# MLP stage: the last block's residual and layer norm moved into the weight staging buffers and spread over four engines

A Trainium2 kernel in raw Bass, reviewed for correctness before it was run.

## The reference

~~~python
import math
import jax
import jax.numpy as jnp
from jax import lax
import numpy as np
D_MODEL = 1024
BATCH = 1
SEQ = 2048
DEPTH = 1
DEC_BATCH = 1
DEC_SEQ = 32
PAST_LEN = 512
CHUNK = 64
N_META = 16
META_PAD = CHUNK - N_META
DN_HEADS = 8
DN_DK = 64
DN_DV = 64
DN_QK = DN_HEADS * DN_DK
DN_V = DN_HEADS * DN_DV
CONV_W = 4
CONV_CH = 2 * DN_QK + DN_V
SWA_HEADS = 8
SWA_KV = 2
SWA_G = SWA_HEADS // SWA_KV
SWA_HD = 64
WINDOW = 128
WIN_CHUNKS = WINDOW // CHUNK
N_BUCKETS = 32
MAX_DIST = 128
D_FF = 4 * D_MODEL
MIX_WIDTH = DN_V + SWA_HEADS * SWA_HD
OFF_Z = CONV_CH
OFF_A = OFF_Z + DN_V
OFF_B = OFF_A + DN_HEADS
OFF_SQ = OFF_B + DN_HEADS
OFF_SK = OFF_SQ + SWA_HEADS * SWA_HD
OFF_SV = OFF_SK + SWA_KV * SWA_HD
PROJ_WIDTH = OFF_SV + SWA_KV * SWA_HD
DEEP_ALPHA = (2 * DEPTH) ** 0.25
DEEP_BETA = (8 * DEPTH) ** -0.25
LN_EPS = 1e-5
NORM_EPS = 1e-6
kernel_name = 'hybrid_deltanet_swa_streaming_step'
def layer_norm(x, g, b):
    xf = x.astype(jnp.float32)
    mu = jnp.mean(xf, -1, keepdims=True)
    var = jnp.mean(jnp.square(xf - mu), -1, keepdims=True)
    return ((xf - mu) * lax.rsqrt(var + LN_EPS) * g.astype(jnp.float32) + b.astype(jnp.float32)).astype(x.dtype)
def l2_normalize(x):
    return x * lax.rsqrt(jnp.sum(jnp.square(x), -1, keepdims=True) + NORM_EPS)
def t5_bucket(rel):
    half = N_BUCKETS // 2
    max_exact = half // 2
    n = jnp.abs(rel)
    large = max_exact + (jnp.log(jnp.maximum(n, 1).astype(jnp.float32) / max_exact)
                         / math.log(MAX_DIST / max_exact) * (half - max_exact)).astype(jnp.int32)
    large = jnp.minimum(large, half - 1)
    return jnp.where(rel > 0, half, 0) + jnp.where(n < max_exact, n, large)
def rel_bias(table, n_q, n_k, key_offset):
    rel = (jnp.arange(n_k)[None, :] - key_offset) - jnp.arange(n_q)[:, None]
    b = table.astype(jnp.float32)[t5_bucket(rel)]
    return b.reshape(n_q, n_k, SWA_KV, SWA_G).transpose(2, 3, 0, 1)
def short_conv(x, buf, w):
    L = x.shape[1]
    xp = jnp.concatenate([buf.astype(x.dtype), x], axis=1)
    y = sum(xp[:, j:j + L] * w[j] for j in range(CONV_W))
    return jax.nn.silu(y), xp[:, -(CONV_W - 1):]
def gated_delta_rule(q, k, v, g, beta, S0, chunk):
    B, L, H, DK = q.shape
    DV = v.shape[-1]
    n = L // chunk
    def blk(t):
        return jnp.moveaxis(t.reshape((B, n, chunk, H) + t.shape[3:]), 3, 1)
    q, k, v, g, beta = blk(q), blk(k), blk(v), blk(g), blk(beta)
    G = jnp.cumsum(g, axis=-1)
    idx = jnp.arange(chunk)
    causal = idx[:, None] >= idx[None, :]
    strict = idx[:, None] > idx[None, :]
    decay = jnp.exp(jnp.where(causal, G[..., :, None] - G[..., None, :], -jnp.inf))
    kk = jnp.einsum('bhnid,bhnjd->bhnij', k, k)
    A = jnp.where(strict, beta[..., :, None] * kk * decay, 0.0)
    T = A + jnp.eye(chunk, dtype=A.dtype)
    W = lax.linalg.triangular_solve(T, (beta * jnp.exp(G))[..., None] * k,
                                    left_side=True, lower=True, unit_diagonal=True)
    U = lax.linalg.triangular_solve(T, beta[..., None] * v,
                                    left_side=True, lower=True, unit_diagonal=True)
    qk = jnp.einsum('bhnid,bhnjd->bhnij', q, k) * decay
    q_dec = q * jnp.exp(G)[..., None]
    k_dec = k * jnp.exp(G[..., -1:] - G)[..., None]
    g_tot = jnp.exp(G[..., -1])
    def step(S, xs):
        W_c, U_c, qk_c, qd_c, kd_c, gt_c = xs
        u = U_c - jnp.einsum('bhck,bhkv->bhcv', W_c, S)
        o = jnp.einsum('bhck,bhkv->bhcv', qd_c, S) + jnp.einsum('bhij,bhjv->bhiv', qk_c, u)
        S = gt_c[..., None, None] * S + jnp.einsum('bhck,bhcv->bhkv', kd_c, u)
        return S, o
    xs = tuple(jnp.moveaxis(t, 2, 0) for t in (W, U, qk, q_dec, k_dec, g_tot))
    S, o = lax.scan(step, S0, xs)
    o = jnp.moveaxis(jnp.moveaxis(o, 0, 2), 1, 3).reshape(B, L, H, DV)
    return o, S
def deltanet_mixer(proj, conv_buf, S0, w_conv, a_log, dt_bias, norm_w, front_pad, chunk):
    B, L, _ = proj.shape
    f32 = jnp.float32
    qkv, conv_state = short_conv(proj[..., :CONV_CH], conv_buf, w_conv)
    qkv = qkv.astype(f32)
    q = l2_normalize(qkv[..., :DN_QK].reshape(B, L, DN_HEADS, DN_DK)) * DN_DK ** -0.5
    k = l2_normalize(qkv[..., DN_QK:2 * DN_QK].reshape(B, L, DN_HEADS, DN_DK))
    v = qkv[..., 2 * DN_QK:].reshape(B, L, DN_HEADS, DN_DV)
    a = proj[..., OFF_A:OFF_B].astype(f32)
    b = proj[..., OFF_B:OFF_SQ].astype(f32)
    g = -jnp.exp(a_log.astype(f32)) * jax.nn.softplus(a + dt_bias.astype(f32))
    beta = jax.nn.sigmoid(b)
    def pad(t):
        return jnp.pad(t, ((0, 0), (front_pad, 0)) + ((0, 0),) * (t.ndim - 2))
    o, S = gated_delta_rule(pad(q), pad(k), pad(v), pad(g), pad(beta), S0.astype(f32), chunk)
    o = o[:, front_pad:]
    z = proj[..., OFF_Z:OFF_A].astype(f32).reshape(B, L, DN_HEADS, DN_DV)
    o = o * lax.rsqrt(jnp.mean(jnp.square(o), -1, keepdims=True) + NORM_EPS) \
        * norm_w.astype(f32) * jax.nn.silu(z)
    return o.reshape(B, L, DN_V).astype(proj.dtype), conv_state, S.astype(S0.dtype)
def sink_attention(q, k, v, bias, key_valid, sinks):
    s = jnp.einsum('bnqhgd,bnshd->bnhgqs', q, k).astype(jnp.float32) * SWA_HD ** -0.5 + bias
    s = jnp.where(key_valid[None, :, None, None, None, :], s, -jnp.inf)
    sink = jnp.broadcast_to(sinks.astype(jnp.float32).reshape(SWA_KV, SWA_G)[None, None, :, :, None, None],
                            s.shape[:-1] + (1,))
    p = jax.nn.softmax(jnp.concatenate([s, sink], axis=-1), axis=-1)[..., :-1]
    return jnp.einsum('bnhgqs,bnshd->bnqhgd', p.astype(v.dtype), v)
def swa_prompt(proj, bias, key_valid, sinks):
    B, Lr, _ = proj.shape
    L = Lr + META_PAD
    n = L // CHUNK
    span = WIN_CHUNKS * CHUNK
    q = jnp.pad(proj[..., OFF_SQ:OFF_SK], ((0, 0), (META_PAD, 0), (0, 0)))
    q = q.reshape(B, n, CHUNK, SWA_KV, SWA_G, SWA_HD)
    k = proj[..., OFF_SK:OFF_SV].reshape(B, Lr, SWA_KV, SWA_HD)
    v = proj[..., OFF_SV:PROJ_WIDTH].reshape(B, Lr, SWA_KV, SWA_HD)
    pads = ((0, 0), (META_PAD + span, 0), (0, 0), (0, 0))
    kp, vp = jnp.pad(k, pads), jnp.pad(v, pads)
    kb = jnp.concatenate([kp[:, j * CHUNK:j * CHUNK + L].reshape(B, n, CHUNK, SWA_KV, SWA_HD)
                          for j in range(WIN_CHUNKS + 1)], axis=2)
    vb = jnp.concatenate([vp[:, j * CHUNK:j * CHUNK + L].reshape(B, n, CHUNK, SWA_KV, SWA_HD)
                          for j in range(WIN_CHUNKS + 1)], axis=2)
    o = sink_attention(q, kb, vb, bias, key_valid, sinks).reshape(B, L, SWA_HEADS * SWA_HD)
    return o[:, META_PAD:], k[:, -WINDOW:], v[:, -WINDOW:]
def swa_sample(proj, cache_k, cache_v, bias, sinks):
    B, D, _ = proj.shape
    q = proj[..., OFF_SQ:OFF_SK].reshape(B, 1, D, SWA_KV, SWA_G, SWA_HD)
    k = proj[..., OFF_SK:OFF_SV].reshape(B, D, SWA_KV, SWA_HD)
    v = proj[..., OFF_SV:PROJ_WIDTH].reshape(B, D, SWA_KV, SWA_HD)
    kb = jnp.concatenate([cache_k.astype(k.dtype), k], axis=1)[:, None]
    vb = jnp.concatenate([cache_v.astype(v.dtype), v], axis=1)[:, None]
    valid = jnp.ones((1, kb.shape[2]), bool)
    o = sink_attention(q, kb, vb, bias, valid, sinks)
    return o.reshape(B, D, SWA_HEADS * SWA_HD), k, v
def post_sublayers(h, mix, w_o, ln1_g, ln1_b, w_ff1, w_ff2, ln2_g, ln2_b):
    h = layer_norm(DEEP_ALPHA * h + mix @ w_o, ln1_g, ln1_b)
    f = jnp.square(jax.nn.relu(h @ w_ff1)) @ w_ff2
    return layer_norm(DEEP_ALPHA * h + f, ln2_g, ln2_b)
def setup_inputs(seed: int = 0) -> dict:
    key = jax.random.key(seed)
    ks = jax.random.split(key, 24)
    f32 = jnp.float32
    def nrm(k, shape, s):
        return jax.random.normal(k, shape, f32) * s
    cache_len = min(WINDOW, PAST_LEN)
    dt = jnp.exp(jax.random.uniform(ks[10], (DEPTH, DN_HEADS), f32, math.log(1e-3), math.log(1e-1)))
    return {
        'x_prompt': nrm(ks[0], (BATCH, SEQ, D_MODEL), 1.0),
        'x_sample': nrm(ks[1], (DEC_BATCH, DEC_SEQ, D_MODEL), 1.0),
        'state_delta': nrm(ks[2], (DEPTH, DEC_BATCH, DN_HEADS, DN_DK, DN_DV), 0.125),
        'state_conv': nrm(ks[3], (DEPTH, DEC_BATCH, CONV_W - 1, CONV_CH), 1.0),
        'cache_swa_k': nrm(ks[4], (DEPTH, DEC_BATCH, cache_len, SWA_KV, SWA_HD), 1.0),
        'cache_swa_v': nrm(ks[5], (DEPTH, DEC_BATCH, cache_len, SWA_KV, SWA_HD), 1.0),
        'meta_tokens': nrm(ks[6], (N_META, D_MODEL), 1.0),
        'ln_in_g': 1.0 + nrm(ks[7], (D_MODEL,), 0.02),
        'ln_in_b': nrm(ks[8], (D_MODEL,), 0.02),
        'w_in': nrm(ks[9], (DEPTH, D_MODEL, PROJ_WIDTH), D_MODEL ** -0.5),
        'w_conv': nrm(ks[11], (DEPTH, CONV_W, CONV_CH), CONV_W ** -0.5),
        'dn_a_log': jnp.log(jax.random.uniform(ks[12], (DEPTH, DN_HEADS), f32, 1.0, 16.0)),
        'dn_dt_bias': dt + jnp.log(-jnp.expm1(-dt)),
        'dn_norm': 1.0 + nrm(ks[13], (DEPTH, DN_DV), 0.02),
        'swa_sinks': nrm(ks[14], (DEPTH, SWA_HEADS), 0.5),
        'rel_bias_table': nrm(ks[15], (N_BUCKETS, SWA_HEADS), 0.5),
        'w_o': nrm(ks[16], (DEPTH, MIX_WIDTH, D_MODEL), MIX_WIDTH ** -0.5 * DEEP_BETA),
        'ln1_g': 1.0 + nrm(ks[17], (DEPTH, D_MODEL), 0.02),
        'ln1_b': nrm(ks[18], (DEPTH, D_MODEL), 0.02),
        'w_ff1': nrm(ks[19], (DEPTH, D_MODEL, D_FF), D_MODEL ** -0.5),
        'w_ff2': nrm(ks[20], (DEPTH, D_FF, D_MODEL), D_FF ** -0.5 * DEEP_BETA),
        'ln2_g': 1.0 + nrm(ks[21], (DEPTH, D_MODEL), 0.02),
        'ln2_b': nrm(ks[22], (DEPTH, D_MODEL), 0.02),
    }
def reference(x_prompt, x_sample, state_delta, state_conv, cache_swa_k, cache_swa_v,
              meta_tokens, ln_in_g, ln_in_b, w_in, w_conv, dn_a_log, dn_dt_bias, dn_norm,
              swa_sinks, rel_bias_table, w_o, ln1_g, ln1_b, w_ff1, w_ff2, ln2_g, ln2_b):
    B = x_prompt.shape[0]
    D = x_sample.shape[1]
    Wc = cache_swa_k.shape[2]
    span = WIN_CHUNKS * CHUNK
    meta = jnp.broadcast_to(meta_tokens.astype(x_prompt.dtype)[None], (B, N_META, D_MODEL))
    hp = layer_norm(jnp.concatenate([meta, x_prompt], axis=1), ln_in_g, ln_in_b)
    hs = layer_norm(x_sample, ln_in_g, ln_in_b)
    n_blk = (hp.shape[1] + META_PAD) // CHUNK
    key_idx = jnp.arange(n_blk)[:, None] * CHUNK + jnp.arange(span + CHUNK)[None, :] - span
    prompt_key_valid = key_idx >= META_PAD
    bias_prompt = rel_bias(rel_bias_table, CHUNK, span + CHUNK, span)
    bias_sample = rel_bias(rel_bias_table, D, Wc + D, Wc)
    zero_conv = jnp.zeros((B, CONV_W - 1, CONV_CH), state_conv.dtype)
    zero_S = jnp.zeros((B, DN_HEADS, DN_DK, DN_DV), state_delta.dtype)
    p_S, p_conv, p_k, p_v, s_S, s_conv, s_k, s_v = [], [], [], [], [], [], [], []
    for l in range(DEPTH):
        proj = hp @ w_in[l]
        dn_o, conv_new, S_new = deltanet_mixer(proj, zero_conv, zero_S, w_conv[l], dn_a_log[l],
                                               dn_dt_bias[l], dn_norm[l], META_PAD, CHUNK)
        sw_o, k_rows, v_rows = swa_prompt(proj, bias_prompt, prompt_key_valid, swa_sinks[l])
        hp = post_sublayers(hp, jnp.concatenate([dn_o, sw_o], axis=-1), w_o[l],
                            ln1_g[l], ln1_b[l], w_ff1[l], w_ff2[l], ln2_g[l], ln2_b[l])
        p_S.append(S_new); p_conv.append(conv_new); p_k.append(k_rows); p_v.append(v_rows)
        proj = hs @ w_in[l]
        dn_o, conv_new, S_new = deltanet_mixer(proj, state_conv[l], state_delta[l], w_conv[l], dn_a_log[l],
                                               dn_dt_bias[l], dn_norm[l], 0, D)
        sw_o, k_rows, v_rows = swa_sample(proj, cache_swa_k[l], cache_swa_v[l], bias_sample, swa_sinks[l])
        hs = post_sublayers(hs, jnp.concatenate([dn_o, sw_o], axis=-1), w_o[l],
                            ln1_g[l], ln1_b[l], w_ff1[l], w_ff2[l], ln2_g[l], ln2_b[l])
        s_S.append(S_new); s_conv.append(conv_new); s_k.append(k_rows); s_v.append(v_rows)
    y_prompt = hp[:, N_META:]
    y_sample = hs
    return (y_prompt, y_sample, jnp.stack(p_S), jnp.stack(p_conv), jnp.stack(p_k), jnp.stack(p_v),
            jnp.stack(s_S), jnp.stack(s_conv), jnp.stack(s_k), jnp.stack(s_v))
_drawn_inputs = setup_inputs
def setup_inputs(seed=0):
    import zlib
    import numpy as np
    out = dict(_drawn_inputs(seed))
    spreads = {}
    factors = {'meta_tokens': 4.355,
     'dn_norm': 23.134,
     'swa_sinks': 200.0,
     'rel_bias_table': 9.404,
     'ln1_g': 2.746,
     'ln1_b': 2.782,
     'ln2_g': 21.007,
     'ln2_b': 21.484,
     'cache_swa_k': 5.482,
     'cache_swa_v': 4.147}
    for name, (base, spread) in spreads.items():
        noise = np.random.default_rng([zlib.crc32(name.encode()), seed]).standard_normal(out[name].shape)
        drawn = base * np.exp(spread * noise) if base else spread * noise
        out[name] = jnp.asarray(drawn.astype(out[name].dtype))
    for name, factor in factors.items():
        out[name] = (out[name] * factor).astype(out[name].dtype)
    return out
~~~

## The kernel before

This version passed the check below.

Parts that the change does not touch are left out, as marked.

~~~python
from contextlib import ExitStack
import numpy as np
import concourse.bass as bass
import concourse.mybir as mybir
F32 = mybir.dt.float32
F32R = mybir.dt.float32r
ALU = mybir.AluOpType
ACT = mybir.ActivationFunctionType
AX = mybir.AxisListType
P = 128
D_MODEL = 1024
KT = D_MODEL // P
SEQ, N_META, DEC = 2048, 16, 32
TILES = 18
FRAME = TILES * P
FRONT = P - N_META
REAL = N_META + SEQ + DEC
SAMPLE0 = FRONT + N_META + SEQ
HEADS, HD = 8, 64
CONV_W = 4
CONV_UNITS, Z_UNIT, SQ_UNIT, SK_UNIT, SV_UNIT, AB_UNIT = 12, 12, 16, 20, 21, 22
UNITS = 23
FF = 4 * D_MODEL
FT = FF // P
WINDOW = 128
OUT_ROWS = SEQ + DEC
BLOCK = 416
BLOCKS = OUT_ROWS // BLOCK
LN_TILE = BLOCK // 4
N_BUCKETS, MAX_DIST = 32, 128
ALPHA = 2 ** 0.25
LN_EPS, NORM_EPS = 1e-5, 1e-6
MASKED = -1e30
LEVELS = (2, 4, 8, 16, 32)
CHUNK, SPAN = 64, 256
SKEW = 513
HIDING = (0, 1, TILES - 1)
REL = SPAN + P - 1
# ... lines 39 to 61 left out
class Memory:
    def __init__(self, nc, ctx, stage):
        self.nc, self.ctx, self.stage, self.sems = nc, ctx, stage, []
    def sb(self, name, shape, dt=F32):
        return self.ctx.enter_context(self.nc.sbuf_tensor(f"{self.stage}_{name}", shape, dt))
    def ps(self, name, shape=(P, 512)):
        return self.ctx.enter_context(self.nc.psum_tensor(f"{self.stage}_{name}", list(shape), F32))
    def sem(self, name):
        self.sems.append(self.ctx.enter_context(self.nc.semaphore(f"{self.stage}_{name}")))
# ... lines 71 to 83 left out
def project_stage(nc, io):
    with ExitStack() as ctx:
        m = Memory(nc, ctx, "a")
        NB = 420
        NBLK = [(n, min(NB, REAL - n)) for n in range(0, REAL, NB)]
        HIST = CONV_W - 1
        PRE = HIST + N_META + SEQ + HIST + DEC
        SRC_S = HIST + N_META + SEQ
# ... lines 92 to 110 left out
        HB = len(NBLK)
        CHUNK_COLS = 2 * P
        CHUNKS = REAL // CHUNK_COLS
        REST = REAL - CHUNKS * CHUNK_COLS
# ... lines 115 to 320 left out
        GATE_STEPS = 6
# ... lines 322 to 540 left out
def mix_stage(nc, io):
    with ExitStack() as ctx:
# ... lines 543 to 616 left out
        CONST_DMAS = 9
        LOADS = 7
        L = len(LEVELS)
        DELTA, ATTENTION = range(0, 4), range(4, 8)
# ... lines 621 to 952 left out
        def _(dve):
# ... lines 954 to 972 left out
            def front(t):
# ... lines 974 to 976 left out
                dve.wait_ge(s["gates_copied"], by(t, 1))
                dve.tensor_scalar(neg_beta[:, p, :], gate[:, HEADS:2 * HEADS], -1.0, None, ALU.mult).then_inc(s["beta_done"], 1)
                dve.wait_ge(s["cum_full"], by(t, 1))
                dve.tensor_copy(cum[:, 0, :], one2[:, 0:HEADS]).then_inc(s["cum_copied"], 1)
                dve.tensor_copy(cum_row[:, :], one2[0:HEADS, P:2 * P]).then_inc(s["cum_copied"], 1)
                dve.wait_ge(s["cum_copied"], by(t, 3, 2))
                dve.tensor_scalar(cum[:, 1, :], cum[:, 0, :], -1.0, None, ALU.mult).then_inc(s["cum_copied"], 1)
                for g in range(2):
                    hs = slice(4 * g, 4 * g + 4)
                    dve.wait_ge(s["gb_full"], by(t, 2, g + 1))
                    dve.tensor_tensor(decay[:, hs, :], heads4(inv[g]), per_head(future, 4), ALU.add).then_inc(s["em_done"], 1)
                    at_end = heads4(inv[g])[:, :, P - 1]
                    dve.tensor_tensor(ends[:, 0, hs], at_end, cum[:, 0, hs], ALU.subtract).then_inc(s["em_done"], 1)
                    dve.tensor_copy(ends[:, 1, hs], at_end).then_inc(s["em_done"], 1)
                for g in range(2):
                    dve.wait_ge(s["rnorm_done"], by(t, 2, g + 1))
                    dve.tensor_tensor(hat[:, p, 4 * g:4 * g + 4, :], qkv[:, 4 * g:4 * g + 4, :], at[:, 4 * g:4 * g + 4, :],
                                      ALU.mult).then_inc(s["hat_done"], 1)
                if t.reaches(2):
                    residual(t.plus(-2))
                for g in range(2):
# ... lines 998 to 1004 left out
                    dve.wait_ge(s["at_done"], by(t, 2, g + 1))
                    dve.tensor_tensor(work[:, hs, :], at[:, hs, :], per_head(first_off, 4), ALU.mult).then_inc(s["n_first"], 1)
                    dve.wait_ge(s["n_first"], by(t, 2, g + 1))
                    dve.tensor_tensor(nn[:, p, hs, :], per_head(ident, 4), work[:, hs, :], ALU.subtract).then_inc(s["n_init"], 1)
                dve.wait_ge(s["qk_full"], by(t, 1))
                dve.tensor_tensor(qk[:, p, :, :], heads4(wide2), decay[:, :, :], ALU.mult).then_inc(s["qk_scaled"], 1)
                dve.wait_ge(s["kv_turned"], by(t, 2, 1))
                dve.wait_ge(s["gate_exps"], by(t, 4))
                for g in range(2):
                    hs = slice(4 * g, 4 * g + 4)
                    dve.tensor_tensor(kd[:, p, hs, :], turned_heads(0, g), across(e_left[:, hs], HD), ALU.mult).then_inc(s["kd_done"], 1)
                if t.reaches(1):
                    dve.wait_ge(s["pt_full"], by(t.plus(-1), 2))
# ... lines 1018 to 1020 left out
                for j, ps in ((0, wide1), (1, wide2)):
                    dve.wait_ge(s["scored"], by(t, 2, j + 1))
                    hs = slice(4 * j, 4 * j + 4)
                    dve.scalar_tensor_tensor(probs[:, hs, :], heads4(ps, SPAN), HD ** -0.5,
                                             bias[:, hs, :], ALU.mult, ALU.add).then_inc(s["s_biased"], 1)
            def hide(number):
                dve.wait_ge(s["hidden_in"], 16 * number + 16)
                dve.tensor_tensor(probs[:, :, :], probs[:, :, :], per_head(key_mask[:, :], HEADS), ALU.add).then_inc(s["hidden_done"], 1)
                dve.wait_ge(s["hidden_done"], number + 1)
            def maxima(t):
# ... lines 1031 to 1038 left out
                dve.wait_ge(s["soft_steps"], by(t, 4, 2))
                dve.tensor_scalar(soft[:, 2, :], soft[:, 1, :], -1.0, None, ALU.mult).then_inc(s["soft_steps"], 1)
                dve.tensor_tensor(soft[:, 3, :], sinks[:, :], soft[:, 1, :], ALU.subtract).then_inc(s["soft_steps"], 1)
            def level(t, l, fill_a, fill_b, fill_c=None):
                for g in range(2):
                    dve.wait_ge(s["r_full"], by(t, 2 * L, 2 * l + g + 1))
                    dve.tensor_tensor(work[:, 4 * g:4 * g + 4, :], heads4(inv[g]), per_head(level_mask[l], 4),
                                      ALU.mult).then_inc(s["r_masked"], 1)
                fill_a()
                for g in range(2):
                    dve.wait_ge(s["x_full"], by(t, 2 * L, 2 * l + g + 1))
                    now = odd_blocks(nn[:, t.parity, 4 * g:4 * g + 4, :], l)
                    dve.tensor_tensor(now, now, odd_blocks(heads4(inv[g]), l), ALU.subtract).then_inc(s["n_done"], 1)
                fill_b()
                if fill_c:
                    fill_c()
            def last_level(t):
# ... lines 1056 to 1059 left out
                for g in range(2):
                    hs = slice(4 * g, 4 * g + 4)
                    dve.wait_ge(s["x_end"], by(t, 2, g + 1))
                    dve.tensor_scalar(nn[0:64, t.parity, hs, 64:P], inv[g][0:64, 0:256].rearrange("p (h c) -> p h c", c=64),
                                      -1.0, None, ALU.mult).then_inc(s["n_final"], 1)
            def residue(t, g):
                ps, hs = (one1, one2)[g], slice(4 * g, 4 * g + 4)
                dve.wait_ge(s["ks_full"], by(t, 2, g + 1))
                eg = across(e_cum[:, t.parity, hs], HD)
                dve.tensor_tensor(rn[:, hs, :], heads4(ps, HD)[:, 0:4, :], eg, ALU.mult).then_inc(s["rn_first"], 1)
                dve.tensor_tensor(o[:, hs, :], heads4(ps, HD)[:, 4:8, :], eg, ALU.mult).then_inc(s["qs_scaled"], 1)
                dve.wait_ge(s["rn_first"], by(t, 2, g + 1))
                dve.tensor_tensor(rn[:, hs, :], rn[:, hs, :], v[:, t.parity, hs, :], ALU.subtract).then_inc(s["rn_done"], 1)
            def residue0(t):
                residue(t, 0)
            def residue1(t):
                residue(t, 1)
            def update(t):
                dve.wait_ge(s["y_full"], by(t, 1))
                dve.wait_ge(s["beta_done"], by(t, 1))
                dve.tensor_tensor(u[:, :, :], heads4(one1, HD), across(neg_beta[:, t.parity, :], HD), ALU.mult).then_inc(s["u_done"], 1)
                dve.tensor_tensor(state[:, :, :], state[:, :, :], across(e_end[:, t.parity, :], HD), ALU.mult).then_inc(s["s_scaled"], 1)
            def new_output(t):
                dve.wait_ge(s["oin_full"], by(t, 1))
                dve.wait_ge(s["qs_scaled"], by(t, 2))
                dve.tensor_tensor(o[:, :, :], o[:, :, :], heads4(one2, HD), ALU.add).then_inc(s["o_done"], 1)
            def new_state(t):
                dve.wait_ge(s["snew_full"], by(t, 1))
                dve.wait_ge(s["s_scaled"], by(t, 1))
                dve.tensor_tensor(state[:, :, :], state[:, :, :], one1[:, 0:4 * HD].rearrange("p (a c) -> p a c", c=HD),
                                  ALU.add).then_inc(s["state_done"], 1)
            def sum_squares(t):
                dve.wait_ge(s["o_squared"], by(t, 1))
                dve.tensor_reduce(o_sum[:, 0, :], o_sq[:, :, :], AX.X, ALU.add).then_inc(s["o_summed"], 1)
            def normalise_o(t):
                dve.wait_ge(s["o_rstd"], by(t, 1))
                for g in range(2):
                    out = o_sq[:, :, :].rearrange("p (j g) c -> p g j c", g=2)[:, g, :, :]
                    dve.tensor_tensor(out, o[:, 4 * g:4 * g + 4, :], across(o_sum[:, 1, 4 * g:4 * g + 4], HD),
                                      ALU.mult).then_inc(s["on_done"], 1)
            def gate_o(t):
                dve.wait_ge(s["ont_full"], by(t, 1))
                dve.wait_ge(s["late_in"], by(t, 32))
                if t.reaches(1):
                    dve.wait_ge(s["mix_lo_done"], by(t.plus(-1), 2))
                dve.scalar_tensor_tensor(mixed[:, 0:4, :], heads4(one1), norm_w[:, 0:1], z[:, :, :], ALU.mult, ALU.mult).then_inc(s["mixd_done"], 1)
            def softmax_sums(t):
                dve.wait_ge(s["sink_exp"], by(t, 1))
                dve.tensor_tensor(soft[:, 4, :], soft[:, 4, :], soft[:, 3, :], ALU.add).then_inc(s["soft_end"], 1)
                dve.wait_ge(s["soft_end"], by(t, 2, 1))
                dve.reciprocal(soft[:, 5, :], soft[:, 4, :]).then_inc(s["soft_end"], 1)
            def scale_attention(t):
                dve.wait_ge(s["pv_full"], by(t, 1))
                dve.wait_ge(s["soft_end"], by(t, 2))
                dve.tensor_tensor(attn[:, :, :], heads4(one2, HD), across(soft[:, 5, :], HD), ALU.mult).then_inc(s["attn_scaled"], 1)
            def residual(t):
                dve.wait_ge(s["wo_full"], by(t, 1))
                dve.wait_ge(s["h1_done"], by(t, 1))
                dve.scalar_tensor_tensor(x1[:, :], res[:, :], ALPHA, wide1[:, :], ALU.mult, ALU.add).then_inc(s["resid_done"], 1)
            def norm_stats(t):
                dve.wait_ge(s["resid_done"], by(t, 1))
                for k in range(2):
                    dve.bn_stats(stats[:, k, :], x1[:, k * 512:(k + 1) * 512]).then_inc(s["ln_halves"], 1)
                dve.wait_ge(s["ln_halves"], by(t, 2))
                pass_waits(dve, s["passed"])
                dve.bn_aggr(mean_var[:, :], stats[:, :, :]).then_inc(s["ln_stats"], 1)
            def norm_shift(t):
                dve.wait_ge(s["ln_rstd"], by(t, 1))
                dve.scalar_tensor_tensor(small[:, 2:3], mean_var[:, 0:1], -1.0, small[:, 1:2], ALU.mult, ALU.mult).then_inc(s["ln_shift"], 1)
            def norm_gain(t):
                dve.wait_ge(s["ln_norm"], by(t, 1))
                dve.tensor_tensor(x1[:, :], x1[:, :], gain[:, :], ALU.mult).then_inc(s["ln_gain"], 1)
            def nothing():
                pass
# ... lines 1134 to 1167 left out
        def _(act):
# ... lines 1169 to 1174 left out
            def front(t):
# ... lines 1176 to 1181 left out
                for g in range(2):
# ... lines 1183 to 1187 left out
                    if g == 0:
                        act.activation(at[:, hs, :], at[:, hs, :], ACT.Exp, scale=-0.5, bias=consts[:, 2:3]).then_inc(s["rnorm_done"], 1)
                    else:
                        act.activation(at[:, hs, :], at[:, hs, :], ACT.Exp, scale=-0.5).then_inc(s["rnorm_done"], 1)
                act.wait_ge(s["cum_copied"], by(t, 3))
                for g in range(2):
# ... lines 1194 to 1199 left out
                for half in range(2):
                    rows = slice(64 * half, 64 * half + 64)
                    act.activation(e_end[rows, p, :], ends[rows, 1, 4 * half:4 * half + 4], ACT.Exp).then_inc(s["gate_exps"], 1)
                act.wait_ge(s["qk_scaled"], by(t, 1))
                for g in range(2):
# ... lines 1205 to 1233 left out
            def rstd_o(t):
                act.wait_ge(s["o_summed"], by(t, 1))
                act.activation(o_sum[:, 1, :], o_sum[:, 0, :], ACT.Ln, scale=1.0 / HD, bias=consts[:, 1:2]).then_inc(s["o_logged"], 1)
                act.wait_ge(s["o_logged"], by(t, 1))
                act.activation(o_sum[:, 1, :], o_sum[:, 1, :], ACT.Exp, scale=-0.5).then_inc(s["o_rstd"], 1)
            def split_attention(t):
                act.wait_ge(s["attn_mixed"], by(t, 1))
# ... lines 1241 to 1251 left out
            def norm_rstd(t):
                act.wait_ge(s["ln_stats"], by(t, 1))
                act.activation(small[:, 0:1], mean_var[:, 1:2], ACT.Ln, bias=consts[:, 0:1]).then_inc(s["ln_log"], 1)
                act.wait_ge(s["ln_log"], by(t, 1))
                act.activation(small[:, 1:2], small[:, 0:1], ACT.Exp, scale=-0.5).then_inc(s["ln_rstd"], 1)
            def normalise(t):
                act.wait_ge(s["ln_shift"], by(t, 1))
                act.activation(x1[:, :], x1[:, :], ACT.Identity, bias=small[:, 2:3], scale=small[:, 1:2]).then_inc(s["ln_norm"], 1)
            def step(t):
                p, pp = t.plus(-1), t.plus(-2)
# ... lines 1262 to 1312 left out
        @block.gpsimd
        def _(pool):
            def step(t):
                if t.reaches(1):
# ... lines 1317 to 1320 left out
                    low(p, DELTA, 2)
            def low(t, rows, count):
                at = slice(rows[0], rows[-1] + 1)
                pool.wait_ge(s["mix_hi_done"], by(t, 2, count))
                pool.tensor_tensor(mix_lo[:, at, :], mixed[:, at, :], mix_hi[:, at, :].bitcast(F32), ALU.subtract).then_inc(s["mix_lo_done"], 1)
            def h1_rows(t):
                pool.wait_ge(s["ln_gain"], by(t, 1))
                pool.wait_ge(s["h1t_full"], by(t, 1))
                pool.wait_ge(s["h1_out"], by(t, 16))
                pool.tensor_tensor(h1[:, :], x1[:, :], shift[:, :], ALU.add).then_inc(s["h1_done"], 1)
            over_tiles(pool, step)
            end = Tile(TILES // 2 - 1, 1, False)
# ... lines 1333 to 1336 left out
def mlp_stage(nc, io):
    with ExitStack() as ctx:
        m = Memory(nc, ctx, "c")
        UNITS1, UNITS2 = FT, FT
        PER = UNITS1 + UNITS2
        QUARTERS, LN_TILES = 4, 4
        GROUP = UNITS1 // LN_TILES
        TOK = LN_TILE
        BUFFERS = 4
        piece = m.sb("piece", [P, 2, BLOCK])
        h_hi, h_lo = m.sb("h_hi", [P, KT, BLOCK], F32R), m.sb("h_lo", [P, KT, BLOCK], F32R)
        mid_hi, mid_lo = m.sb("mid_hi", [P, FT, BLOCK], F32R), m.sb("mid_lo", [P, FT, BLOCK], F32R)
        positive, square = m.sb("positive", [P, BLOCK]), m.sb("square", [P, 2, BLOCK])
        spare = m.sb("spare", [P, 7])
        raw = m.sb("raw", [P, BUFFERS, KT, P])
        w_hi, w_lo = m.sb("w_hi", [P, 2, KT, P], F32R), m.sb("w_lo", [P, 2, KT, P], F32R)
        out = m.sb("out", [P, KT, BLOCK])
        x, y = m.sb("x", [TOK, 2, D_MODEL]), m.sb("y", [TOK, D_MODEL])
        gain, shift = m.sb("gain", [TOK, D_MODEL]), m.sb("shift", [TOK, D_MODEL])
        ident, eps = m.sb("ident", [P, P]), m.sb("eps", [P, 1])
        stats, mean_var = m.sb("stats", [TOK, 2, 2, 6]), m.sb("mean_var", [TOK, 2, 2])
        small = m.sb("small", [TOK, 2, 3])
        bank1 = [m.ps(f"bank1{p}") for p in range(2)]
        bank2 = [m.ps(f"bank2{p}") for p in range(2)]
        turned = [m.ps(f"turned{p}", (P, D_MODEL)) for p in range(2)]
        first_in = [m.sem(f"first_in{half}") for half in range(2)]
        consts_in, eps_set, passed = m.sem("consts_in"), m.sem("eps_set"), m.sem("passed")
        raw_in = [m.sem(f"raw_in{p}") for p in range(BUFFERS)]
        piece_in = [m.sem(f"piece_in{p}") for p in range(2)]
        w_hi_done, w_lo_done = m.sem("w_hi_done"), m.sem("w_lo_done")
        h_hi_done, h_lo_done = m.sem("h_hi_done"), m.sem("h_lo_done")
        positive_done = m.sem("positive_done")
        product_done, squared = m.sem("product_done"), m.sem("squared")
        mid_hi_done, mid_lo_done = m.sem("mid_hi_done"), m.sem("mid_lo_done")
        res_in = [m.sem(f"res_in{p}") for p in range(2)]
        out_done, out_turned, resid_done = m.sem("out_done"), m.sem("out_turned"), m.sem("resid_done")
        ln_halves, ln_stats, ln_log, ln_rstd = m.sem("ln_halves"), m.sem("ln_stats"), m.sem("ln_log"), m.sem("ln_rstd")
        ln_shift, ln_norm, ln_gain = m.sem("ln_shift"), m.sem("ln_norm"), m.sem("ln_gain")
        y_done, y_out = m.sem("y_done"), m.sem("y_out")
        ctx.callback(m.clear_semaphores)
        block = ctx.enter_context(nc.Block())
        FREE = 4
        counted_ahead = (w_lo_done, product_done, squared, out_done, resid_done, y_done)
        def one(i):
            return slice(i, i + 1) if isinstance(i, int) else bass.ds(i, 1)
        def tokens(first, n):
            return slice(first, first + n) if isinstance(first, int) else bass.ds(first, n)
        def over_blocks(engine, step):
            step(0, False, True)
            with engine.Fori(1, BLOCKS - 1) as b:
                step(b, True, True)
            step(BLOCKS - 1, True, False)
        @block.sync
        def _(sp):
            for half in range(2):
                ks = slice(4 * half, 4 * half + 4)
                sp.dma_start(out[:, ks, :], io["h1_cols"][:, ks, P:P + BLOCK]).then_inc(first_in[half], 16)
            def load_constants():
                for dst, src in ((gain, io["ln2_g"].partition_broadcast(TOK)), (shift, io["ln2_b"].partition_broadcast(TOK)),
                                 (ident, io["ident"])):
                    sp.dma_start(dst[:, :], src).then_inc(consts_in, 16)
            def load(u, p, number):
                sp.wait_ge(w_lo_done, FREE + number + 1 - BUFFERS)
                sp.dma_start(raw[:, p, :, :], io["w_ff"][one(u)].rearrange("o p k n -> (o p) k n")).then_inc(raw_in[p], 16)
            def load_piece(b, k, p):
                sp.wait_ge(h_lo_done, b * KT + k - 1)
                sp.dma_start(piece[:, p, :], io["h1_cols"][:, one(k), tokens(P + b * BLOCK, BLOCK)]
                             .rearrange("p o c -> p (o c)")).then_inc(piece_in[p], 16)
            def load_res(b, i, p):
                sp.wait_ge(y_done, FREE + b * LN_TILES + i - 1)
                sp.dma_start(x[:, p, :], io["h1_rows"][tokens(P + b * BLOCK + i * TOK, TOK), :]).then_inc(res_in[p], 16)
            def store(b, i):
                sp.wait_ge(y_done, FREE + b * LN_TILES + i + 1)
                sp.dma_start(io["y"][tokens(b * BLOCK + i * TOK, TOK), :], y[:, :]).then_inc(y_out, 16)
            def step(b, norm, more):
                with sp.Fori(0, LN_TILES // 2) as i2:
                    for p in range(2):
                        i = i2 * 2 + p
                        if norm:
                            load_res(b - 1, i, p)
                        for u in range(GROUP):
                            load(i * GROUP + u, u % BUFFERS, b * PER + i * GROUP + u)
                        if norm:
                            store(b - 1, i)
                if not norm:
                    load_constants()
                with sp.Fori(0, KT // 2) as c2:
                    for c in range(2):
                        if more:
                            load_piece(b + 1, c2 * 2 + c, c)
                        for q in range(QUARTERS):
                            u = c * QUARTERS + q + c2 * 8 + UNITS1
                            load(u, q, b * PER + u)
            over_blocks(sp, step)
            for i in range(2):
                load_res(BLOCKS - 1, i, i)
            for i in range(LN_TILES):
                store(BLOCKS - 1, i)
                if i < 2:
                    load_res(BLOCKS - 1, i + 2, i)
            sp.wait_ge(y_out, 16 * BLOCKS * LN_TILES + 16)
        @block.tensor
        def _(pe):
            def unit(n, place, psum, src_hi, src_lo, start, stop):
                pe.wait_ge(w_lo_done, FREE + n + 1)
                for k in range(KT):
                    last = three_products(pe, psum[:, 0:BLOCK], w_hi[:, place % 2, k, :], w_lo[:, place % 2, k, :],
                                          src_hi[:, k, :], src_lo[:, k, :], start and k == 0, stop and k == KT - 1)
                last.then_inc(product_done, 1)
            def turn(b, i):
                p = i % 2
                pe.wait_ge(out_done, FREE + (b + 1) * KT)
                pe.wait_ge(consts_in, 48)
                pe.wait_ge(resid_done, FREE + b * LN_TILES + i - 1)
                for c in range(KT):
                    last = pe.transpose(turned[p][0:TOK, c * P:c * P + P], out[:, c, i * TOK:i * TOK + TOK], ident[:, :])
                last.then_inc(out_turned, 1)
            def step(b, norm, more):
                pe.wait_ge(h_lo_done, (b + 1) * KT)
                for i in range(LN_TILES):
                    if norm:
                        turn(b - 1, i)
                    with pe.Fori(0, GROUP // BUFFERS) as j:
                        for p in range(BUFFERS):
                            done = b * UNITS1 + i * GROUP + j * BUFFERS + p
                            pe.wait_ge(squared, FREE + done - 1)
                            unit(b * PER + i * GROUP + j * BUFFERS + p, p, bank1[p % 2], h_hi, h_lo, True, True)
                with pe.Fori(0, KT // 2) as c2:
                    for c in range(2):
                        pe.wait_ge(out_done, FREE + b * KT + c2 * 2 + c - 1)
                        for q in range(QUARTERS):
                            pe.wait_ge(mid_lo_done, b * UNITS1 + (q + 1) * KT)
                            unit(b * PER + UNITS1 + c2 * 8 + c * QUARTERS + q, q, bank2[c],
                                 mid_hi[:, q * KT:q * KT + KT, :], mid_lo[:, q * KT:q * KT + KT, :],
                                 q == 0, q == QUARTERS - 1)
            over_blocks(pe, step)
            for i in range(LN_TILES):
                turn(BLOCKS - 1, i)
        @block.gpsimd
        def _(pool):
            with pool.Fori(0, BLOCKS * PER // BUFFERS) as i:
                for p in range(BUFFERS):
                    pool.wait_ge(w_hi_done, i * BUFFERS + p + 1)
                    pool.tensor_tensor(w_lo[:, p % 2, :, :], raw[:, p, :, :], w_hi[:, p % 2, :, :].bitcast(F32),
                                       ALU.subtract).then_inc(w_lo_done, 1)
        @block.scalar
        def _(act):
            act.preload_act_table_set("natural_log_exp_and_others")
            act.wait_ge(eps_set, 1)
            def high(n, fill, p):
                act.wait_ge(raw_in[p], fill * 16 + 16)
                act.wait_ge(product_done, FREE + n - 1)
                act.activation(w_hi[:, p % 2, :, :], raw[:, p, :, :], ACT.Copy).then_inc(w_hi_done, 1)
            def rstd(b, i, p):
                n = b * LN_TILES + i + 1
                act.wait_ge(ln_stats, n)
                act.activation(small[:, p, 0:1], mean_var[:, p, 1:2], ACT.Ln, bias=eps[0:TOK, :]).then_inc(ln_log, 1)
                act.wait_ge(ln_log, n)
                act.activation(small[:, p, 1:2], small[:, p, 0:1], ACT.Exp, scale=-0.5).then_inc(ln_rstd, 1)
            def normalise(b, i, p):
                act.wait_ge(ln_shift, b * LN_TILES + i + 1)
                act.activation(x[:, p, :], x[:, p, :], ACT.Identity, bias=small[:, p, 2:3], scale=small[:, p, 1:2]).then_inc(ln_norm, 1)
            def step(b, norm, more):
                with act.Fori(0, LN_TILES // 2) as i2:
                    for p in range(2):
                        i = i2 * 2 + p
                        for u in range(GROUP):
                            high(b * PER + i * GROUP + u, b * (PER // BUFFERS) + i * (GROUP // BUFFERS) + u // BUFFERS,
                                 u % BUFFERS)
                            if norm and u == 3:
                                rstd(b - 1, i, p)
                                normalise(b - 1, i, p)
                with act.Fori(0, UNITS2 // BUFFERS) as j:
                    for u in range(BUFFERS):
                        high(b * PER + UNITS1 + j * BUFFERS + u, (b * PER + UNITS1) // BUFFERS + j
                             if isinstance(b, int) else b * (PER // BUFFERS) + UNITS1 // BUFFERS + j, u)
            for k in range(KT):
                act.wait_ge(first_in[k // 4], 16)
                act.activation(h_hi[:, k, :], out[:, k, :], ACT.Copy).then_inc(h_hi_done, 1)
            over_blocks(act, step)
            for i in range(LN_TILES):
                rstd(BLOCKS - 1, i, i % 2)
                normalise(BLOCKS - 1, i, i % 2)
        @block.vector
        def _(dve):
            dve.memset(eps[:, :], LN_EPS).then_inc(eps_set, 1)
            for p, ahead in enumerate(counted_ahead):
                dve.memset(spare[:, p:p + 1], 0.0).then_inc(ahead, FREE)
            dve.memset(spare[:, 6:7], 0.0).then_inc(y_out, 16)
            def split_piece(b, k, half, p):
                n = b * KT + k + 1
                dve.wait_ge(piece_in[p], half * 16 + 16)
                dve.tensor_copy(h_hi[:, one(k), :], piece[:, p:p + 1, :]).then_inc(h_hi_done, 1)
                dve.wait_ge(h_hi_done, n)
                dve.tensor_tensor(h_lo[:, one(k), :], piece[:, p:p + 1, :], h_hi[:, one(k), :].bitcast(F32),
                                  ALU.subtract).then_inc(h_lo_done, 1)
            def split_mid(b, f, u):
                p, n = u % 2, b * UNITS1 + f + 1
                dve.wait_ge(product_done, FREE + b * PER + f + 1)
                src = bank1[p][:, 0:BLOCK]
                dve.tensor_scalar(positive[:, :], src, 0.0, None, ALU.max).then_inc(positive_done, 1)
                dve.wait_ge(positive_done, n)
                dve.scalar_tensor_tensor(square[:, p, :], src, 0.0, positive[:, :], ALU.max, ALU.mult).then_inc(squared, 1)
                dve.wait_ge(squared, FREE + n)
                dve.tensor_copy(mid_hi[:, one(f), :], square[:, p:p + 1, :]).then_inc(mid_hi_done, 1)
                dve.wait_ge(mid_hi_done, n)
                dve.tensor_tensor(mid_lo[:, one(f), :], square[:, p:p + 1, :], mid_hi[:, one(f), :].bitcast(F32),
                                  ALU.subtract).then_inc(mid_lo_done, 1)
            def statistics(b, i, p, pair):
                n = b * LN_TILES + i + 1
                dve.wait_ge(res_in[p], (b * 2 + pair + 1) * 16)
                dve.wait_ge(out_turned, n)
                dve.scalar_tensor_tensor(x[:, p, :], x[:, p, :], ALPHA, turned[p][0:TOK, :], ALU.mult, ALU.add).then_inc(resid_done, 1)
                dve.wait_ge(resid_done, FREE + n)
                for k in range(2):
                    dve.bn_stats(stats[:, p, k, :], x[:, p, k * 512:(k + 1) * 512]).then_inc(ln_halves, 1)
                dve.wait_ge(ln_halves, n * 2)
                pass_waits(dve, passed)
                dve.bn_aggr(mean_var[:, p, :], stats[:, p, :, :]).then_inc(ln_stats, 1)
            def norm_shift(b, i, p):
                dve.wait_ge(ln_rstd, b * LN_TILES + i + 1)
                dve.scalar_tensor_tensor(small[:, p, 2:3], mean_var[:, p, 0:1], -1.0, small[:, p, 1:2], ALU.mult, ALU.mult).then_inc(ln_shift, 1)
            def norm_scale(b, i, p):
                n = b * LN_TILES + i + 1
                dve.wait_ge(ln_norm, n)
                dve.wait_ge(consts_in, 48)
                dve.tensor_tensor(x[:, p, :], x[:, p, :], gain[:, :], ALU.mult).then_inc(ln_gain, 1)
                dve.wait_ge(ln_gain, n)
                dve.wait_ge(y_out, n * 16)
                dve.tensor_tensor(y[:, :], x[:, p, :], shift[:, :], ALU.add).then_inc(y_done, 1)
            def step(b, norm, more):
                with dve.Fori(0, LN_TILES // 2) as i2:
                    for i in range(2):
                        for u in range(GROUP):
                            split_mid(b, i2 * 2 * GROUP + i * GROUP + u, u)
                            if norm and u == 0:
                                statistics(b - 1, i2 * 2 + i, i, i2)
                            if norm and u == 1:
                                norm_shift(b - 1, i2 * 2 + i, i)
                            if norm and u == 2:
                                norm_scale(b - 1, i2 * 2 + i, i)
                with dve.Fori(0, KT // 2) as c2:
                    for c in range(2):
                        if more:
                            dve.wait_ge(product_done, FREE + b * PER + UNITS1)
                            split_piece(b + 1, c2 * 2 + c, b * (KT // 2) + c2, c)
                        dve.wait_ge(product_done, FREE + b * PER + UNITS1 + c2 * 8 + (c + 1) * QUARTERS)
                        dve.tensor_copy(out[:, one(c2 * 2 + c), :], bank2[c][:, 0:BLOCK].unsqueeze(1)).then_inc(out_done, 1)
            for k in range(KT):
                dve.wait_ge(h_hi_done, k + 1)
                dve.tensor_tensor(h_lo[:, k, :], out[:, k, :], h_hi[:, k, :].bitcast(F32), ALU.subtract).then_inc(h_lo_done, 1)
            over_blocks(dve, step)
            for pair in range(LN_TILES // 2):
                for p in range(2):
                    statistics(BLOCKS - 1, pair * 2 + p, p, pair)
                for p in range(2):
                    norm_shift(BLOCKS - 1, pair * 2 + p, p)
                    norm_scale(BLOCKS - 1, pair * 2 + p, p)
def layout(inputs):
    a = {k: np.asarray(v) for k, v in inputs.items()}
    f = np.float32
    out = {}
    out["x"] = np.concatenate([np.zeros((FRONT, D_MODEL), f), a["meta_tokens"], a["x_prompt"][0], a["x_sample"][0],
                               np.zeros((FRAME - SAMPLE0 - DEC, D_MODEL), f)])
    w = a["w_in"][0]
    off_a, off_b, off_sq = 2048, 2056, 2064
    off_sk, off_sv = 2576, 2704
    cols = [w[:, 0:2048]]
    for t in range(4):
        cols += [w[:, off_sq + 64 * t:off_sq + 64 * t + 64], w[:, off_sq + 256 + 64 * t:off_sq + 320 + 64 * t]]
    cols += [w[:, off_sk:off_sv], w[:, off_sv:off_sv + 128]]
    even_odd = [0, 2, 4, 6, 1, 3, 5, 7]
    cols += [w[:, off_a:off_b][:, even_odd], np.zeros((D_MODEL, 24), f), w[:, off_b:off_sq][:, even_odd],
             np.zeros((D_MODEL, 88), f)]
    w = np.concatenate(cols, axis=1)
    out["w_in"] = w.reshape(KT, P, UNITS, P).transpose(2, 1, 0, 3)
# ... lines 1613 to 1637 left out
    out["norm_w"] = np.tile(a["dn_norm"][0], 2).reshape(P, 1)
# ... lines 1639 to 1647 left out
SCRATCH = {"skew": (HEADS, P, SKEW), "h1_rows": (FRAME, D_MODEL), "h1_cols": (P, KT, FRAME),
           "h_rows": (FRAME, D_MODEL), "proj": (AB_UNIT, P, FRAME), "gates": (2 * HEADS, FRAME)}
OUTPUTS = {"y": (OUT_ROWS, D_MODEL), "state_prompt": (P, 4, HD), "state_sample": (P, 4, HD), "k_prompt": (P, P), "v_prompt": (P, P),
# ... lines 1651 to 1656 left out
def kernel(**inputs):
# ... lines 1658 to 1661 left out
    io = {name: nc.dram_tensor(f"in_{name}", array.shape, F32, kind="ExternalInput").ap()
          for name, array in arrays.items()}
    for name, shape in SCRATCH.items():
        io[name] = nc.dram_tensor(f"scratch_{name}", shape, F32, kind="Internal").ap()
    for name, shape in OUTPUTS.items():
        io[name] = nc.dram_tensor(f"out_{name}", shape, F32, kind="ExternalOutput").ap()
# ... lines 1668 to 1670 left out
    def states(s):
        return s.transpose(1, 0, 2).reshape(1, 1, HEADS, HD, HD)
    def rows(s, n):
        return s[:, :n].T.reshape(1, 1, n, 2, HD)
    def history(s):
# ... lines 1676 to 1682 left out
~~~

## The change

After the last block no weights remain to be loaded, so the four `raw` buffers are free. The change loads the last block's four residual tiles into them ahead of time, one tile per buffer, and gives each tile its own slot in `stats`, `mean_var` and `small`. VectorE centres each tile and applies the gain while ScalarE computes the reciprocal deviation. For the first three tiles ScalarE then scales and GpSimd adds the shift, and for the last tile VectorE does both in one instruction. The serial tail through the single `y` buffer becomes a pipeline.

~~~diff
--- before.py
+++ after.py
@@ -1353,10 +1353,10 @@
         out = m.sb("out", [P, KT, BLOCK])
         x, y = m.sb("x", [TOK, 2, D_MODEL]), m.sb("y", [TOK, D_MODEL])
         gain, shift = m.sb("gain", [TOK, D_MODEL]), m.sb("shift", [TOK, D_MODEL])
         ident, eps = m.sb("ident", [P, P]), m.sb("eps", [P, 1])
-        stats, mean_var = m.sb("stats", [TOK, 2, 2, 6]), m.sb("mean_var", [TOK, 2, 2])
-        small = m.sb("small", [TOK, 2, 3])
+        stats, mean_var = m.sb("stats", [TOK, LN_TILES, 2, 6]), m.sb("mean_var", [TOK, LN_TILES, 2])
+        small = m.sb("small", [TOK, LN_TILES, 3])
         bank1 = [m.ps(f"bank1{p}") for p in range(2)]
         bank2 = [m.ps(f"bank2{p}") for p in range(2)]
         turned = [m.ps(f"turned{p}", (P, D_MODEL)) for p in range(2)]
         first_in = [m.sem(f"first_in{half}") for half in range(2)]
@@ -1372,16 +1372,21 @@
         out_done, out_turned, resid_done = m.sem("out_done"), m.sem("out_turned"), m.sem("resid_done")
         ln_halves, ln_stats, ln_log, ln_rstd = m.sem("ln_halves"), m.sem("ln_stats"), m.sem("ln_log"), m.sem("ln_rstd")
         ln_shift, ln_norm, ln_gain = m.sem("ln_shift"), m.sem("ln_norm"), m.sem("ln_gain")
         y_done, y_out = m.sem("y_done"), m.sem("y_out")
+        last_in = [m.sem(f"last_in{i}") for i in range(LN_TILES)]
+        last_centred, last_scaled = m.sem("last_centred"), m.sem("last_scaled")
+        last_shifted, final_done = m.sem("last_shifted"), m.sem("final_done")
         ctx.callback(m.clear_semaphores)
         block = ctx.enter_context(nc.Block())
         FREE = 4
         counted_ahead = (w_lo_done, product_done, squared, out_done, resid_done, y_done)
         def one(i):
             return slice(i, i + 1) if isinstance(i, int) else bass.ds(i, 1)
         def tokens(first, n):
             return slice(first, first + n) if isinstance(first, int) else bass.ds(first, n)
+        def last_rows(i):
+            return raw[0:TOK, i, :, :].rearrange("t k n -> t (k n)")
         def over_blocks(engine, step):
             step(0, False, True)
             with engine.Fori(1, BLOCKS - 1) as b:
                 step(b, True, True)
@@ -1427,14 +1432,18 @@
                         for q in range(QUARTERS):
                             u = c * QUARTERS + q + c2 * 8 + UNITS1
                             load(u, q, b * PER + u)
             over_blocks(sp, step)
-            for i in range(2):
-                load_res(BLOCKS - 1, i, i)
+            first = (BLOCKS - 1) * BLOCK
             for i in range(LN_TILES):
-                store(BLOCKS - 1, i)
-                if i < 2:
-                    load_res(BLOCKS - 1, i + 2, i)
+                sp.wait_ge(w_lo_done, FREE + BLOCKS * PER - BUFFERS + i + 1)
+                sp.dma_start(last_rows(i), io["h1_rows"][P + first + i * TOK:P + first + (i + 1) * TOK, :]).then_inc(last_in[i], 16)
+            for i in range(LN_TILES):
+                if i < LN_TILES - 1:
+                    sp.wait_ge(last_shifted, i + 1)
+                else:
+                    sp.wait_ge(final_done, 1)
+                sp.dma_start(io["y"][first + i * TOK:first + (i + 1) * TOK, :], last_rows(i)).then_inc(y_out, 16)
             sp.wait_ge(y_out, 16 * BLOCKS * LN_TILES + 16)
         @block.tensor
         def _(pe):
             def unit(n, place, psum, src_hi, src_lo, start, stop):
@@ -1478,8 +1487,11 @@
                 for p in range(BUFFERS):
                     pool.wait_ge(w_hi_done, i * BUFFERS + p + 1)
                     pool.tensor_tensor(w_lo[:, p % 2, :, :], raw[:, p, :, :], w_hi[:, p % 2, :, :].bitcast(F32),
                                        ALU.subtract).then_inc(w_lo_done, 1)
+            for i in range(LN_TILES - 1):
+                pool.wait_ge(last_scaled, i + 1)
+                pool.tensor_tensor(last_rows(i), last_rows(i), shift[:, :], ALU.add).then_inc(last_shifted, 1)
         @block.scalar
         def _(act):
             act.preload_act_table_set("natural_log_exp_and_others")
             act.wait_ge(eps_set, 1)
@@ -1514,10 +1526,12 @@
                 act.wait_ge(first_in[k // 4], 16)
                 act.activation(h_hi[:, k, :], out[:, k, :], ACT.Copy).then_inc(h_hi_done, 1)
             over_blocks(act, step)
             for i in range(LN_TILES):
-                rstd(BLOCKS - 1, i, i % 2)
-                normalise(BLOCKS - 1, i, i % 2)
+                rstd(BLOCKS - 1, i, i)
+                if i < LN_TILES - 1:
+                    act.wait_ge(last_centred, i + 1)
+                    act.activation(last_rows(i), last_rows(i), ACT.Identity, scale=small[:, i, 1:2]).then_inc(last_scaled, 1)
         @block.vector
         def _(dve):
             dve.memset(eps[:, :], LN_EPS).then_inc(eps_set, 1)
             for p, ahead in enumerate(counted_ahead):
@@ -1541,19 +1555,18 @@
                 dve.tensor_copy(mid_hi[:, one(f), :], square[:, p:p + 1, :]).then_inc(mid_hi_done, 1)
                 dve.wait_ge(mid_hi_done, n)
                 dve.tensor_tensor(mid_lo[:, one(f), :], square[:, p:p + 1, :], mid_hi[:, one(f), :].bitcast(F32),
                                   ALU.subtract).then_inc(mid_lo_done, 1)
-            def statistics(b, i, p, pair):
+            def statistics(b, i, bank, rows, slot):
                 n = b * LN_TILES + i + 1
-                dve.wait_ge(res_in[p], (b * 2 + pair + 1) * 16)
                 dve.wait_ge(out_turned, n)
-                dve.scalar_tensor_tensor(x[:, p, :], x[:, p, :], ALPHA, turned[p][0:TOK, :], ALU.mult, ALU.add).then_inc(resid_done, 1)
+                dve.scalar_tensor_tensor(rows, rows, ALPHA, turned[bank][0:TOK, :], ALU.mult, ALU.add).then_inc(resid_done, 1)
                 dve.wait_ge(resid_done, FREE + n)
                 for k in range(2):
-                    dve.bn_stats(stats[:, p, k, :], x[:, p, k * 512:(k + 1) * 512]).then_inc(ln_halves, 1)
+                    dve.bn_stats(stats[:, slot, k, :], rows[:, k * 512:(k + 1) * 512]).then_inc(ln_halves, 1)
                 dve.wait_ge(ln_halves, n * 2)
                 pass_waits(dve, passed)
-                dve.bn_aggr(mean_var[:, p, :], stats[:, p, :, :]).then_inc(ln_stats, 1)
+                dve.bn_aggr(mean_var[:, slot, :], stats[:, slot, :, :]).then_inc(ln_stats, 1)
             def norm_shift(b, i, p):
                 dve.wait_ge(ln_rstd, b * LN_TILES + i + 1)
                 dve.scalar_tensor_tensor(small[:, p, 2:3], mean_var[:, p, 0:1], -1.0, small[:, p, 1:2], ALU.mult, ALU.mult).then_inc(ln_shift, 1)
             def norm_scale(b, i, p):
@@ -1569,9 +1582,10 @@
                     for i in range(2):
                         for u in range(GROUP):
                             split_mid(b, i2 * 2 * GROUP + i * GROUP + u, u)
                             if norm and u == 0:
-                                statistics(b - 1, i2 * 2 + i, i, i2)
+                                dve.wait_ge(res_in[i], ((b - 1) * 2 + i2 + 1) * 16)
+                                statistics(b - 1, i2 * 2 + i, i, x[:, i, :], i)
                             if norm and u == 1:
                                 norm_shift(b - 1, i2 * 2 + i, i)
                             if norm and u == 2:
                                 norm_scale(b - 1, i2 * 2 + i, i)
@@ -1585,14 +1599,17 @@
             for k in range(KT):
                 dve.wait_ge(h_hi_done, k + 1)
                 dve.tensor_tensor(h_lo[:, k, :], out[:, k, :], h_hi[:, k, :].bitcast(F32), ALU.subtract).then_inc(h_lo_done, 1)
             over_blocks(dve, step)
-            for pair in range(LN_TILES // 2):
-                for p in range(2):
-                    statistics(BLOCKS - 1, pair * 2 + p, p, pair)
-                for p in range(2):
-                    norm_shift(BLOCKS - 1, pair * 2 + p, p)
-                    norm_scale(BLOCKS - 1, pair * 2 + p, p)
+            for i in range(LN_TILES):
+                rows = last_rows(i)
+                dve.wait_ge(last_in[i], 16)
+                statistics(BLOCKS - 1, i, i % 2, rows, i)
+                dve.wait_ge(ln_stats, (BLOCKS - 1) * LN_TILES + i + 1)
+                dve.scalar_tensor_tensor(rows, rows, mean_var[:, i, 0:1], gain[:, :], ALU.subtract, ALU.mult).then_inc(last_centred, 1)
+            dve.wait_ge(ln_rstd, BLOCKS * LN_TILES)
+            dve.wait_ge(last_centred, LN_TILES)
+            dve.scalar_tensor_tensor(rows, rows, small[:, i, 1:2], shift[:, :], ALU.mult, ALU.add).then_inc(final_done, 1)
 def layout(inputs):
     a = {k: np.asarray(v) for k, v in inputs.items()}
     f = np.float32
     out = {}
~~~

## The check

The check is the build for the chip, then a run in the instruction-level simulator with its race detector on. The run must end, and the outputs must be finite and agree with the reference within bounds. The ways it can end:

A. it passes
B. a data race: two accesses to the same memory (SBUF, PSUM or DRAM) that nothing orders, a PSUM bank conflict among them
C. a semaphore race: a wait that different increments can meet, or an increment or clear that is not ordered with a wait and can change what the wait sees
D. deadlock or hang: instructions wait on each other for ever, whether the build finds the cycle, the simulator stops, or the run times out
E. NaN or inf turns up in an output or on the way
F. wrong values: finite, but they differ from the reference by more than the check allows
G. a read of memory that was never written or still holds another tile's data, or an access out of bounds
H. the build refuses the kernel: no space, an operand or instruction that the hardware rules do not allow, or a check of the builder such as low-precision accumulation
I. the chip stops the program with an error

## The review, before the run

**ScalarE tail, the scale operand (least trusted).** For tile i below 3 the ACT stream is:
- `rstd(BLOCKS - 1, i, i)`, which issues Ln, waits `ln_log`, then issues Exp into `small[:, p, 1:2]` with an increment of `ln_rstd`;
- `act.wait_ge(last_centred, i + 1)`;
- an Identity with `scale=small[:, i, 1:2]`.

The Identity reads the four bytes per partition that the Exp just wrote. Only a completion wait or an explicit drain can order the two.

`last_centred` comes from VectorE. Its instruction follows `dve.wait_ge(ln_stats, ...)` and reads only `rows`, `mean_var` and `gain`. VectorE does not wait on `ln_rstd` until after its four-tile loop.

For i = 0, ACT starts Ln at `ln_stats` 17, and VectorE starts centring at the same count. `last_centred` can reach 1 while Exp is still in flight. Nothing else on ACT waits for `ln_rstd` 17. Tiles 1 and 2 repeat this with counts 18 and 19.

The old path was closed. `normalise` waited on `ln_shift`, and VectorE issued `norm_shift` only after `ln_rstd`. That chain proved the Exp complete, and the new code drops it.

Program order on one engine does not close the gap. The Trainium skill's "VectorE: DVE Perf Modes" page reports stale reads on a same-engine read-after-write without a semaphore, and names a ScalarE result used as the next op's `scale`. The kernel follows that rule elsewhere: `act.wait_ge(ln_log, n)`, `dve.wait_ge(positive_done, n)`, and the new `dve.wait_ge(ln_stats, ...)`. The missing line is a wait on `ln_rstd` for `(BLOCKS - 1) * LN_TILES + i + 1` before the Identity.

**Reuse of `raw`: safe.** SP waits for `FREE + BLOCKS * PER - BUFFERS + i + 1` = 321 + i. Unit 316 + i uses buffer i, and its `w_lo` makes the count 4 + 316 + i + 1. GpSimd had waited on `w_hi_done`, so ACT's read is also finished.

**Views: safe.** `last_rows(i)` is 104 by 8·128 = 1024, contiguous and starting at partition 0. DRAM rows end at 128 + 2080 = 2208 of 2304.

**PSUM `turned`: safe.** `turn` waits for `resid_done` of tile i − 2. `statistics` still increments it once per tile, and bank i % 2 matches.

**Slots: safe.** Slots 0 and 1 were last used for block 3. VectorE passed `ln_norm` for those tiles before the tail, so their readers are done.

**VectorE tail: safe.** Centring waits on `ln_halves` and `ln_stats`. The last instruction waits on `ln_rstd` 20 and `last_centred` 4; `i` and `rows` still hold tile 3.

**GpSimd: safe.** It waits on `last_scaled`. `shift` is ordered through VectorE's earlier `consts_in` wait.

**Stores and counts: safe.** Tiles 0 to 2 wait on `last_shifted`, and tile 3 on `final_done`. `y_out` reaches 16 + 20·16 = 336, the final wait. The largest VectorE wait on it is 256, before any tail store. `res_in` counts are unchanged for blocks 0 to 3. Each `last_in` has a single DMA.

**Deadlock: none found.** All 320 weight units finish without the tail, and each tail chain runs forward.

**Space: safe.** The slots add about 136 bytes per partition, for roughly 208.8 kB in total against about 213 kB usable.

**Numerics: safe.** `(x - mean) * gain * rstd + shift` is the same layer norm. If the simulator executes ACT in order, the values would be right, so the fault should appear as a detector report.

Chances: A 7%, B 87%, C 2%, D 1%, E 0.5%, F 1%, G 0.5%, H 1%, I 0%.

Forecast: B.

## The result

The version failed with a data race.

~~~text
RaceCondition: Single-core race (core 0)
READ(c_small) without proper synchronization with prior op WRITE(c_small) which is Activation instruction #1672, but this READ is only synchronized with Activation instructions through #1671.
Prior Instruction I-11167 : ACT Activation wait:S[c_ln_log]>=17 out=[dt.float32@c_small_set+1:[[12, 104], [1, 1]]] in=[dt.float32@c_small_set:[[12, 104], [1, 1]], 0, -0.5, 0] func=ActivationFunctionType.Exp  update:S[c_ln_rstd]++1
Current Instruction I-11169 : ACT Activation wait:S[c_last_centred]>=1 out=[dt.float32@c_raw_set:[[4096, 104], [1, 1024]]] in=[dt.float32@c_raw_set:[[4096, 104], [1, 1024]], 0, dt.float32@c_small_set+1:[[12, 104], [1, 1]], 0] func=ActivationFunctionType.Identity  update:S[c_last_scaled]++1
~~~

## The repair

A later version passed the same check. Against the failing version:

~~~diff
--- before.py
+++ after.py
@@ -1523,18 +1523,19 @@
                         high(b * PER + UNITS1 + j * BUFFERS + u, (b * PER + UNITS1) // BUFFERS + j
                              if isinstance(b, int) else b * (PER // BUFFERS) + UNITS1 // BUFFERS + j, u)
             for k in range(KT):
                 act.wait_ge(first_in[k // 4], 16)
                 act.activation(h_hi[:, k, :], out[:, k, :], ACT.Copy).then_inc(h_hi_done, 1)
             over_blocks(act, step)
             for i in range(LN_TILES):
                 rstd(BLOCKS - 1, i, i)
                 if i < LN_TILES - 1:
+                    act.wait_ge(ln_rstd, (BLOCKS - 1) * LN_TILES + i + 1)
                     act.wait_ge(last_centred, i + 1)
                     act.activation(last_rows(i), last_rows(i), ACT.Identity, scale=small[:, i, 1:2]).then_inc(last_scaled, 1)
         @block.vector
         def _(dve):
             dve.memset(eps[:, :], LN_EPS).then_inc(eps_set, 1)
             for p, ahead in enumerate(counted_ahead):
                 dve.memset(spare[:, p:p + 1], 0.0).then_inc(ahead, FREE)
             dve.memset(spare[:, 6:7], 0.0).then_inc(y_out, 16)
             def split_piece(b, k, half, p):
~~~

## Why

**The lines.** The ScalarE tail runs, for each `i`:

- `rstd(BLOCKS - 1, i, i)`, which ends in an Exp writing `small[:, p, 1:2]` with `p = i` and incrementing `ln_rstd`;
- `act.wait_ge(last_centred, i + 1)`, for `i < LN_TILES - 1`;
- the Identity on `last_rows(i)` with `scale=small[:, i, 1:2]`.

The Identity reads the column that the Exp directly before it writes. Both are ScalarE instructions, and the detector does not take program order as completion.

**What the waits prove.** `BLOCKS` is 2080 / 416 = 5, so for `i = 0` the count `n` in `rstd` is 4·4 + 0 + 1 = 17. The Exp waits for `ln_log` 17, which proves that the Ln before it is finished. Nothing on ScalarE then waits for `ln_rstd` 17.

The wait on `last_centred` does not fill the gap. VectorE's centring instruction waits for `ln_stats` 17 and reads `rows`, `mean_var` and `gain`. The Ln waits for that same `ln_stats` 17. So after `ln_stats` reaches 17, two chains run independently: Ln then Exp on ScalarE, and centring on VectorE. `last_centred` reaching 1 says nothing about the Exp. In its tail, VectorE waits for `ln_rstd` only after its loop over all four tiles.

**How this matches the message.** The prior instruction is an Exp with `wait:S[c_ln_log]>=17`, output `c_small_set+1` and row step 12. In `[TOK, LN_TILES, 3]` a row is 4·3 = 12 elements, so the output is slot 0, column 1. The current instruction is an Identity with `wait:S[c_last_centred]>=1` on 1024 elements at the start of `c_raw_set`, and its scale is that same address. That is tile 0.

The read is synchronised with ScalarE "only" through #1671, while the write is #1672. This fits the Ln being #1671, covered by `ln_log`, with the Exp left uncovered.

**Why the earlier version was clean.** `normalise` waited for `ln_shift`. VectorE issued `norm_shift` only after `dve.wait_ge(ln_rstd, ...)`. That round trip proved that the Exp had finished. The change replaced it with a centring step that does not depend on the reciprocal deviation, so the proof was lost with it.

**The repair.** Its one added line is `act.wait_ge(ln_rstd, (BLOCKS - 1) * LN_TILES + i + 1)` before the Identity, so 17, 18 and 19 for the three tiles. Only the Exp in `rstd` increments `ln_rstd`, once per tile. Blocks 0 to 3 give 16, so 17 can be met only when tile 0's Exp has completed. It cannot hang, because the Exp is earlier on the same engine and does not depend on the Identity.

This cures the fault rather than silencing the check, because the wait is on the completion of the writer itself. The retained `last_centred` wait guards a different pair: VectorE writes `rows` in place and ScalarE then reads them. The order of the two waits does not matter.

The repair touches nothing else. The reuse of `raw`, the extra slots, the GpSimd additions and the stores are the same in the version that passed.

**Not settled.** The message names tile 0 only. Tiles 1 and 2 have the same code and received the same wait, but no separate report for them is shown. Whether the failing version would have given right values in the simulator is also not shown.

## On a chip

It could do harm: an Identity that starts before the Exp's result has landed would scale its tile with stale bytes of `small`, and the output rows would be wrong without an error. The Trainium skill's "VectorE: DVE Perf Modes" reports such stale reads on trn2, including a ScalarE accumulator output used as the next op's `scale`, though not this plain activation output. Here the wait on a 1024-element centring step may often give the Exp time to finish, but nothing guarantees it and no chip run is shown.

## The review in hindsight

The review was right, and it named the exact pair that the detector reported. The deciding step was to ask what `last_centred` proves rather than note that a wait was present: it listed what the centring instruction reads and saw that "VectorE does not wait on `ln_rstd` until after its four-tile loop." Comparing with the old `normalise` chain through `ln_shift` then showed which proof had been dropped. The missing line it proposed, with its count, is the repair.

One small flaw: it says that the skill page names "a ScalarE result used as the next op's `scale`". The page speaks of a ScalarE accumulator output, which is narrower than the Exp's ordinary output here. The forecast did not depend on this, since the kernel's own waits, such as the one on `ln_log`, already show the rule that was broken.

## What to carry to other kernels

When a change splits a serial chain so that two engines work in parallel, list for each operand, per-partition `scale` and `bias` included, which wait proves that its writer completed. A wait on another engine's increment proves that the incrementing instruction is complete, together with the work whose completion that engine had waited for before it; it does not by itself prove that an earlier instruction of the waiting engine is complete. On ScalarE, VectorE or GpSimd, a writer that is an earlier compute instruction on the same engine has to be covered too, by an explicit drain or by a completion wait, either directly, as in the one-line repair, or through another engine, as in the old `ln_shift` chain. When a removed step had been waiting on a semaphore, check who else relied on that wait.
